# A change to a kernel

A Trainium2 kernel in raw Bass. Each change is traced through the code before it is run; then its result is given, and at the end why.

## The inputs

From the reference program:

~~~python
D_MODEL = 1024
BATCH = 1
SEQ = 256
DEPTH = 1
CHUNK = 64
Q_BLOCK = 128
EPS = 1e-6
D_ATTN = D_MODEL // 2
HEAD_DIM = 64
N_HEADS = D_ATTN // HEAD_DIM
N_IDX_HEADS = 4
IDX_DIM = 64
TOPK_MAX = 256
D_POOL = D_MODEL // 2
POOL_WINDOWS = (2, 4, 8, 16)
N_POOL_GROUPS = len(POOL_WINDOWS)
POOL_GROUP_DIM = D_POOL // N_POOL_GROUPS
N_BRANCH = 2
N_EXPERTS = 32
TOP_K_EXPERTS = 4
D_EXPERT = D_MODEL
SWIGLU_LIMIT = 7.0
SWIGLU_ALPHA = 1.702
_WIDTHS = (D_ATTN, D_ATTN, D_ATTN, N_IDX_HEADS * IDX_DIM, IDX_DIM, N_IDX_HEADS, D_POOL, N_BRANCH * D_MODEL)
D_IN_PROJ = sum(_WIDTHS)
SPLIT_OFFSETS = tuple(int(v) for v in np.cumsum(_WIDTHS)[:-1])
kernel_name = "hybrid_dsa_pool_moe_block"
_drawn_inputs = setup_inputs
def setup_inputs(seed: int = 0) -> dict:
    key = jax.random.key(seed)
    ks = jax.random.split(key, 20)
    f32 = jnp.float32
    nrm = lambda k, shape, s: jax.random.normal(k, shape, f32) * s
    return {
        "x": nrm(ks[0], (BATCH, SEQ, D_MODEL), 1.0),
        "attn_norm_g": 1.0 + nrm(ks[1], (DEPTH, D_MODEL), 0.05),
        "w_in": nrm(ks[2], (DEPTH, D_MODEL, D_IN_PROJ), D_MODEL ** -0.5),
        "q_norm_g": 1.0 + nrm(ks[3], (DEPTH, HEAD_DIM), 0.05),
        "k_norm_g": 1.0 + nrm(ks[4], (DEPTH, HEAD_DIM), 0.05),
        "pool_w": nrm(ks[5], (DEPTH, N_POOL_GROUPS, POOL_GROUP_DIM, POOL_GROUP_DIM), POOL_GROUP_DIM ** -0.5),
        "pool_b": nrm(ks[6], (DEPTH, D_POOL), 0.02),
        "pool_scale": 1.0 + nrm(ks[7], (DEPTH, D_POOL), 0.05),
        "w_branch_attn": nrm(ks[8], (DEPTH, D_ATTN, D_MODEL), D_ATTN ** -0.5),
        "w_branch_pool": nrm(ks[9], (DEPTH, D_POOL, D_MODEL), D_POOL ** -0.5),
        "w_out": nrm(ks[10], (DEPTH, D_MODEL, D_MODEL), D_MODEL ** -0.5),
        "ffn_norm_g": 1.0 + nrm(ks[11], (DEPTH, D_MODEL), 0.05),
        "router_w": nrm(ks[12], (DEPTH, D_MODEL, N_EXPERTS), D_MODEL ** -0.5),
        "router_b": nrm(ks[13], (DEPTH, N_EXPERTS), 0.01),
        "expert_w1": nrm(ks[14], (DEPTH, N_EXPERTS, D_MODEL, 2 * D_EXPERT), D_MODEL ** -0.5),
        "expert_b1": nrm(ks[15], (DEPTH, N_EXPERTS, 2 * D_EXPERT), 0.02),
        "expert_w2": nrm(ks[16], (DEPTH, N_EXPERTS, D_EXPERT, D_MODEL), D_EXPERT ** -0.5),
        "expert_b2": nrm(ks[17], (DEPTH, N_EXPERTS, D_MODEL), 0.02),
    }
def setup_inputs(seed=0):
    import zlib
    import numpy as np
    out = dict(_drawn_inputs(seed))
    spreads = {}
    factors = {'q_norm_g': 4.13, 'k_norm_g': 3.072, 'expert_b1': 5.503, 'expert_b2': 6.362}
    for name, (base, spread) in spreads.items():
        noise = np.random.default_rng([zlib.crc32(name.encode()), seed]).standard_normal(out[name].shape)
        drawn = base * np.exp(spread * noise) if base else spread * noise
        out[name] = __import__('jax').numpy.asarray(drawn.astype(out[name].dtype))
    for name, factor in factors.items():
        out[name] = (out[name] * factor).astype(out[name].dtype)
    return out
~~~

## The kernel

This version passes the check below. Parts that the changes do not touch are left out, as marked.

~~~python
from contextlib import ExitStack
import concourse.bass as bass
from concourse import mybir
F32 = mybir.dt.float32
I32 = mybir.dt.int32
U32 = mybir.dt.uint32
ALU = mybir.AluOpType
ACT = mybir.ActivationFunctionType
AX_X = mybir.AxisListType.X
P = 128
BANK = 512
EPS = 1e-6
# ... lines 13 to 17 left out
TOP_EXPERTS = 4
# ... lines 19 to 21 left out
SLOTS = 64
FIRST_SLOTS = 64
def block_kernel(nc, x, attn_norm_g, w_in, q_norm_g, k_norm_g, pool_w, pool_b, pool_scale,
                 w_branch_attn, w_branch_pool, w_out, ffn_norm_g, router_w, router_b,
                 expert_w1, expert_b1, expert_w2, expert_b2, out):
    _, T, D = x.shape
    HD = q_norm_g.shape[1]
    DA = w_branch_attn.shape[1]
    H = DA // HD
    G = len(POOL_WINDOWS)
    E = router_w.shape[2]
    FE = expert_w2.shape[2]
    IH, ID = 4, 64
    TT = T // P
    KD = D // P
    KA = DA // P
    TOPK = min(TOPK_MAX, T // 4)
    KEYS = [P * (tt + 1) for tt in range(TT)]
    KEY_AT = [0, KEYS[0]]
    KEYS_ALL = sum(KEYS)
    COL_IQ = 3 * DA
    COL_IK = COL_IQ + IH * ID
    COL_IW = COL_IK + ID
    COL_U = COL_IW + IH
    COL_G = COL_U + DA
    W_IDX = COL_U - COL_IQ
# ... lines 48 to 50 left out
    B_WA, B_WP, B_WO = B_G0 + 4, B_G0 + 5, B_G0 + 6
# ... lines 52 to 57 left out
    with ExitStack() as ctx:
        def sb(name, shape, dt=F32):
            return ctx.enter_context(nc.sbuf_tensor(name, shape, dt))
        def sem(name):
            return ctx.enter_context(nc.semaphore(name))
        ring = sb("ring", [P, RING, 2048])
        S0 = SLOT_W1[1]
        def scratch(slot, at, size):
            flat = ring[:, :, :].rearrange("p s n -> p (s n)")
            base = (S0 + slot) * 2048 + at
            return flat[:, base:base + size]
        hT = scratch(0, 0, KD * T).rearrange("p (k t) -> p k t", k=KD)
# ... lines 70 to 72 left out
        attnT = scratch(1, 1024, KA * T).rearrange("p (k t) -> p k t", k=KA)
        qT = scratch(2, 0, KA * T).rearrange("p (k t) -> p k t", k=KA)
        kT = scratch(2, 1024, KA * T).rearrange("p (k t) -> p k t", k=KA)
# ... lines 76 to 78 left out
        mergedT = scratch(5, 0, KD * T).rearrange("p (k t) -> p k t", k=KD)
        probsT = scratch(6, 1024, H * KEYS_ALL)
        iqT = scratch(6, 1024, 2 * T).rearrange("p (b t) -> p b t", b=2)
        ikT = scratch(6, 1536, T)
        relu = scratch(6, 1792, IH * KEYS_ALL).rearrange("p (h n) -> p h n", h=IH)
# ... lines 84 to 101 stand in the diff
        ones = sb("ones", [P, P])
        before = sb("before", [P, P])
        slot_id = sb("slot_id", [P, 2 * SLOTS])
        expert_id = sb("expert_id", [P, TOP_EXPERTS * E])
        slot_fb = expert_id
        rw = sb("rw", [P, KD, E])
        rb = sb("rb", [P, E])
        unselected = work[:, 3, 0:KEYS_ALL]
        vec_rows = sb("vec_rows", [26, P])
        vecs = sb("vecs", [P, 26])
        V_G1, V_G2, V_PB, V_PS, V_QK = 0, 8, 16, 20, 24
        pool_wsb = sb("pool_wsb", [P, G, P])
# ... lines 114 to 124 left out
        rt8 = sb("rt8", [P, TT, 8])
        ri8 = sb("ri8", [P, TT, 8], U32)
        rid = sb("rid", [P, TT, 8])
        rexp = sb("rexp", [P, TT, 8])
        rsum = sb("rsum", [P, TT, 4])
# ... lines 130 to 136 stand in the diff
        bank = [ctx.enter_context(nc.psum_tensor(f"bank{i}", [P, BANK], F32)) for i in range(8)]
        acc = bank[0:4]
        ps_gate, ps_lin, ps_out, ps_gather = bank[4:8]
        x_in = [sem(f"x_in{i}") for i in range(TT)]
        small_in = sem("small_in")
        block_in = [sem(f"block_in{i}") for i in range(N_BLOCKS)]
        b2_in = sem("b2_in")
# ... lines 144 to 165 stand in the diff
                self.eng, self.step, self.n = eng, step, 0
            def link(self, ins):
                self.n += 1
                ins.then_inc(self.step, 1)
                self.eng.wait_ge(self.step, self.n)
# ... lines 171 to 173 left out
        def block_w(i, width, rows=KD):
            return at_block(i)[:, 0:rows * width].rearrange("p (k n) -> p k n", k=rows)
        def heads(ap):
            return ap.rearrange("p (h d) -> p h d", h=H)
        def logit_ps(tt, h):
            if tt == 0:
                return bank[2 + h % 2][:, (h // 2) * P:(h // 2 + 1) * P]
            return bank[(4 if h % 2 == 0 else 0) + h // 4][:, (h // 2 % 2) * T:(h // 2 % 2 + 1) * T]
# ... lines 182 to 185 left out
        PROB_AT = {u: BANK * j + P * i for j, job in enumerate(PROB_JOBS) for i, u in enumerate(job)}
        GATE_BANK = [2, 3, 4, 5]
        def w1_slot(parity, c):
            return ring[:, SLOT_W1[parity] + c, :]
        def w2_slot(c):
            return ring[:, SLOT_W2 + c, :]
        def w1_dram(e, c):
            return expert_w1[0][bass.ds(e, 1), c * P:(c + 1) * P, :].rearrange("a p n -> p (a n)")
        def w2_dram(e, c):
# ... lines 195 to 219 stand in the diff
            for j in range(4):
                mm = pe.transpose(ps_gate[:, j * P:(j + 1) * P], act_e[:, j * P:(j + 1) * P], ident[:, :])
            return mm
        def down(pe, w, c):
            for k in (2 * c, 2 * c + 1):
                at = (k % 4) * P + (k // 4) * SLOTS
                for half in range(2):
                    col = (k % 2) * D + half * BANK
# ... lines 228 to 254 stand in the diff
                sp.dma_start(xs[:, tt, :], x[0, tt * P:(tt + 1) * P, :]).then_inc(x_in[tt], 16)
            def used(i):
                done, n = {B_IDX: (s["iw_ps"], 1), B_K: (s["k_ps"], TT), B_Q: (s["q_ps"], TT), B_V: (s["v_ps"], TT),
                           B_U: (s["uT_ps"], 2), B_WA: (s["branch_ps"], 2 * TT), B_WP: (s["branch_ps"], 2 * TT),
                           B_WO: (s["out_ps"], 2 * TT)}.get(i, (s["gate_ps"], TT * (i - B_G0 + 1)))
                sp.wait_ge(done, n)
            def load_block(i):
                if i == B_IDX:
                    dst, src = block_w(i, W_IDX), w_in[0][:, COL_IQ:COL_U]
                elif i < B_WA:
                    col = {B_K: DA, B_Q: 0, B_V: 2 * DA, B_U: COL_U}.get(i, COL_G + (i - B_G0) * BANK)
                    dst, src = block_w(i, BANK), w_in[0][:, col:col + BANK]
                elif i == B_WA:
                    dst, src = block_w(i, D, KA), w_branch_attn[0]
                elif i == B_WP:
                    dst, src = block_w(i, D, KA), w_branch_pool[0]
                else:
                    half = i - B_WO
                    dst, src = block_w(i, D, KD // 2), w_out[0][half * D // 2:(half + 1) * D // 2, :]
                if i >= POSITIONS:
                    used(i - POSITIONS)
                sp.dma_start(dst, src.rearrange("(k p) n -> p k n", p=P)).then_inc(block_in[i], 16)
            def load_w1(e, parity, c):
                sp.dma_start(w1_slot(parity, c), w1_dram(e, c)).then_inc(w1_in[parity][c], 16)
            def load_w2(e, c):
                sp.dma_start(w2_slot(c).rearrange("p (k n) -> p k n", k=2), w2_dram(e, c)).then_inc(w2_in[c], 16)
            for i in range(N_BLOCKS):
                load_block(i)
                if i == B_IDX:
                    sp.wait_ge(s["vec_row_ok"], 16 * 6)
# ... lines 285 to 297 left out
            sp.wait_ge(s["mergedT_ps"], 2 * TT)
# ... lines 299 to 307 left out
            def w1_of(e, parity):
                for c in range(W1_CHUNKS):
                    if c < W1_CHUNKS - 1:
                        sp.wait_ge(w1_used, e * (W1_CHUNKS - 1) + (c + 3 - 2 * W1_CHUNKS))
                    else:
                        sp.wait_ge(gemm1, e - 1)
                    load_w1(e, parity, c)
            def w2_of(e):
                for c in range(W2_CHUNKS):
                    if c < W2_CHUNKS - 1:
                        sp.wait_ge(w2_used, e * (W2_CHUNKS - 1) + (c + 2 - W2_CHUNKS))
                    else:
                        sp.wait_ge(gemm2, e)
# ... lines 321 to 331 stand in the diff
            sp.wait_ge(s["most_ok"], 1)
            most_reg = sp.value_load(most_i[0:1, 0:1], min_val=0, max_val=T)
            with sp.If(most_reg > FIRST_SLOTS):
                with sp.Fori(0, PASSES) as r:
                    with sp.Fori(0, E) as e:
                        sp.wait_ge(acc_done, (r * E + e) * (2 * TT) + 2 * TT)
                        for c in range(W1_CHUNKS):
                            sp.dma_start(w1_slot(0, c), w1_dram(e, c)).then_inc(f_w, 16)
                        for c in range(W2_CHUNKS):
                            sp.dma_start(w2_slot(c).rearrange("p (k n) -> p k n", k=2), w2_dram(e, c)).then_inc(f_w, 16)
            for j in range(2 * TT):
                tt, cols = j // 2, slice((j % 2) * BANK, (j % 2 + 1) * BANK)
                sp.wait_ge(s["result_ok"], j + 1)
                sp.dma_start(out[0, tt * P:(tt + 1) * P, cols], xs[:, tt, cols]).then_inc(s["stored"], 16)
            sp.wait_ge(s["stored"], 16 * 2 * TT)
        @block.gpsimd
        def _(pool):
            chain = Chain(pool, pool_step)
            chain.link(nc.gpsimd.memset(ident[:, :], 0.0))
            nc.gpsimd.affine_select(out=ident[:, :], in_=ident[:, :], compare_op=ALU.not_equal, fill=1.0,
                                    base=0, pattern=[[-1, P]], channel_multiplier=1).then_inc(s["ident_ok"], 1)
            chain.link(nc.gpsimd.memset(ones[:, :], 1.0))
            nc.gpsimd.affine_select(out=before[:, :], in_=ones[:, :], compare_op=ALU.is_gt, fill=0.0,
                                    base=0, pattern=[[1, P]], channel_multiplier=-1).then_inc(s["consts"], 1)
            nc.gpsimd.iota(slot_id[:, :], [[0, 2], [1, SLOTS]], base=1, channel_multiplier=0,
                           allow_small_or_imprecise_dtypes=True).then_inc(s["consts"], 1)
            nc.gpsimd.iota(expert_id[:, :], [[0, TOP_EXPERTS], [1, E]], base=0, channel_multiplier=0,
                           allow_small_or_imprecise_dtypes=True).then_inc(s["consts"], 1)
            chain.link(nc.gpsimd.iota(inv_count[:, :, :], [[0, G], [1, 16]], base=1, channel_multiplier=0,
                                      allow_small_or_imprecise_dtypes=True))
            for g, w in enumerate(POOL_WINDOWS):
                nc.gpsimd.tensor_scalar_min(inv_count[:, g, :], inv_count[:, g, :], float(w)).then_inc(s["consts"], 1)
            pool.wait_ge(s["uT_sb"], 2)
            pool.wait_ge(s["inv_ok"], 1)
            src = uT
            for j in range(G):
                dst = (sumT, diffT)[j % 2]
# ... lines 369 to 375 left out
                nc.gpsimd.tensor_tensor(diffT[:, j, :], diffT[:, j, :], uT[:, j, :], ALU.subtract).then_inc(s["diff_ok"], 1)
                src = dst
        @block.scalar
        def _(act):
# ... lines 380 to 420 left out
            for tt in range(TT):
                act.wait_ge(s["dots_ps"], tt + 1)
                for r in range(2):
                    src = bank[2 + 2 * tt + r][:, 0:2 * KEYS[tt]].rearrange("p (b n) -> p b n", b=2)
                    dst = relu[:, r:IH:2, KEY_AT[tt]:KEY_AT[tt] + KEYS[tt]]
# ... lines 426 to 459 left out
            for b in range(2):
                act.wait_ge(s["pooled_ps"], b + 1)
                for g in (2 * b, 2 * b + 1):
                    chain.link(nc.scalar.activation(pooledT[:, g, :], bank[b][:, (g % 2) * T:(g % 2 + 1) * T], ACT.Identity,
                                                    bias=vecs[:, V_PB + g:V_PB + g + 1]))
                    nc.scalar.activation(pooledT[:, g, :], pooledT[:, g, :], ACT.Copy,
                                         scale=vecs[:, V_PS + g:V_PS + g + 1]).then_inc(s["pooled_sb"], 1)
            sigmoids(3)
            for j in range(2 * TT):
                act.wait_ge(s["mergedT_ps"], j + 1)
                tt, half = j // 2, j % 2
                nc.scalar.copy(mergedT[:, 4 * half:4 * half + 4, tt * P:(tt + 1) * P],
                               bank[6 + half][:, :].rearrange("p (k t) -> p k t", k=4)).then_inc(s["mergedT_sb"], 1)
            act.wait_ge(s["attn_ps"], TT)
            act.dma_start(b2_all, expert_b2[0]).then_inc(b2_in, 16)
            for tt in range(TT):
                part = stats[:, 1, 2 * tt:2 * tt + 1]
                rms = stats[:, 1, 2 * tt + 1:2 * tt + 2]
                act.wait_ge(s["x1_ok"], 2 * tt + 1)
                chain.link(nc.scalar.activation(hTe, xs[:, tt, 0:BANK], ACT.Square, accum_out=part))
                chain.link(nc.scalar.activation(part, part, ACT.Identity, bias=eps[:, 0:1], scale=1.0 / D))
                for b in range(2 - tt):
                    act.wait_ge(s["x1T_ps"], 2 * tt + b + 1)
                    nc.scalar.copy(x1T[:, 2 * tt + b, :, :], bank[4 + 2 * tt + b][:, :].rearrange("p (k t) -> p k t", k=4)).then_inc(s["x1T_act"], 1)
                act.wait_ge(s["x1_ok"], 2 * tt + 2)
                chain.link(nc.scalar.activation(hTe, xs[:, tt, BANK:D], ACT.Square, accum_out=rms))
                nc.scalar.activation(rms, rms, ACT.Sqrt, bias=part, scale=1.0 / D).then_inc(s["x1_rms"], 1)
                if tt:
                    act.wait_ge(s["weightT_ps"], 1)
                    nc.scalar.copy(weightT[:, 0:P], ps_lin[0:E, 0:P]).then_inc(s["weightT_sb"], 1)
                act.wait_ge(s["rt_top"], tt + 1)
                nc.scalar.activation(rexp[:, tt, 0:TOP_EXPERTS], rt8[:, tt, 0:TOP_EXPERTS], ACT.Exp,
                                     bias=rsum[:, tt, 0:1], accum_out=rsum[:, tt, 1:2]).then_inc(s["rt_exp"], 1)
# ... lines 493 to 519 stand in the diff
            nc.vector.memset(eps[:, :], EPS).then_inc(s["vec_ok"], 1)
            dve.wait_ge(s["vec_ps"], 1)
            nc.vector.tensor_copy(vecs[:, :], ps_out[:, 0:26]).then_inc(s["vec_ok"], 1)
            for tt in range(TT):
                dve.wait_ge(s["x_rms"], tt + 1)
                chain.link(nc.vector.reciprocal(stats[:, 0, TT + tt:TT + tt + 1], stats[:, 0, TT + tt:TT + tt + 1]))
                nc.vector.tensor_scalar(xn[:, tt, :], xs[:, tt, :], stats[:, 0, TT + tt:TT + tt + 1], None, ALU.mult).then_inc(s["x_norm"], 1)
            dve.wait_ge(s["vec_ok"], 2)
            for tt in range(TT):
                dve.wait_ge(s["xT_ps"], 2 * tt + 1)
                gain = vecs[:, V_G1:V_G1 + 4].rearrange("p (k a) -> p k a", a=1).to_broadcast([P, 4, P])
                nc.vector.tensor_tensor(hT[:, 0:4, tt * P:(tt + 1) * P], bank[2 * tt][:, :].rearrange("p (k t) -> p k t", k=4),
                                        gain, ALU.mult).then_inc(s["hT_dve"], 1)
            dve.wait_ge(s["consts"], 3 + G)
            nc.vector.reciprocal(inv_count[:, :, :], inv_count[:, :, :]).then_inc(s["inv_ok"], 1)
            chain.link(nc.vector.tensor_tensor(qk_gain[:, :], vecs[:, V_QK:V_QK + 1], vecs[:, V_QK + 1:V_QK + 2], ALU.mult))
            chain.link(nc.vector.tensor_scalar(qk_gain[:, :], qk_gain[:, :], HD ** -0.5, None, ALU.mult))
            def norm_heads(n, src, dst):
                dve.wait_ge(s["kq_sq"], n + 1)
                nc.vector.tensor_reduce(head_ss[:, n, :], heads(squares), AX_X, ALU.add).then_inc(s["kq_ss"], 1)
                dve.wait_ge(s["kq_rms"], n + 1)
                chain.link(nc.vector.reciprocal(head_ss[:, n, :], head_ss[:, n, :]))
                inv = head_ss[:, n, :].rearrange("p (h a) -> p h a", a=1).to_broadcast([P, H, HD])
                nc.vector.tensor_tensor(heads(dst), heads(src), inv, ALU.mult).then_inc(s["kq_norm"], 1)
            for tt in range(TT):
                norm_heads(tt, bank[tt][:, :], kn[:, tt, :])
            dve.wait_ge(s["iw_sb"], 1)
            for tt in range(TT):
                keys = slice(KEY_AT[tt], KEY_AT[tt] + KEYS[tt])
                dve.wait_ge(s["relu_ok"], 2 * tt + 2)
# ... lines 550 to 574 left out
                nc.vector.tensor_scalar(neg_max[:, tt, :], max_l[:, tt, :], -1.0, None, ALU.mult).then_inc(s["negmax"], 1)
            dve.wait_ge(small_in, 16 * 7)
            gain = vecs[:, V_G2:V_G2 + KD].rearrange("p (k a) -> p k a", a=1).to_broadcast([P, KD, E])
# ... lines 578 to 583 left out
                nc.vector.tensor_tensor(heads(attn[:, tt, :]), heads(bank[tt][:, :]), inv, ALU.mult).then_inc(s["attn_ok"], 1)
            for tt in range(TT):
                dve.wait_ge(s["attnT_ps"], tt + 1)
                nc.vector.tensor_copy(attnT[:, :, tt * P:(tt + 1) * P], bank[6 + tt][:, :].rearrange("p (k t) -> p k t", k=KA)).then_inc(s["attnT_sb"], 1)
            dve.wait_ge(s["gate_sb"], 4 * TT)
            for j in range(2 * TT):
                tt, half = j // 2, j % 2
# ... lines 591 to 596 left out
                nc.vector.tensor_tensor(merged[:, tt, cols], merged[:, tt, cols], g_p, ALU.add).then_inc(s["merge_ok"], 1)
            def add_out(j):
                tt, half = j // 2, j % 2
                cols = slice(half * BANK, (half + 1) * BANK)
                dve.wait_ge(s["out_ps"], j + 1)
                nc.vector.tensor_tensor(xs[:, tt, cols], xs[:, tt, cols], bank[j][:, :], ALU.add).then_inc(s["x1_ok"], 1)
            hot = onehot[:, 0, :].rearrange("p (k e) -> p k e", k=TOP_EXPERTS)
            weighted = onehot[:, 1, :].rearrange("p (k e) -> p k e", k=TOP_EXPERTS)
            def choose(tt):
# ... lines 606 to 609 left out
                nc.vector.scalar_tensor_tensor(out=logit[:, tt, :], in0=bank[7 - tt][:, 0:E],
                                               scalar=rstd, in1=rb[:, :], op0=ALU.mult, op1=ALU.add).then_inc(s["logits2_read"], 1)
# ... lines 612 to 615 left out
                ids = rid[:, tt, 0:TOP_EXPERTS].rearrange("p (k a) -> p k a", a=1).to_broadcast([P, TOP_EXPERTS, E])
                chain.link(nc.vector.tensor_tensor(hot, expert_id[:, :].rearrange("p (k e) -> p k e", k=TOP_EXPERTS), ids, ALU.is_equal))
                nc.vector.tensor_reduce(chosen[:, tt, :], onehot[:, 0, :].rearrange("p (k e) -> p e k", k=TOP_EXPERTS), AX_X, ALU.add).then_inc(s["rt_ok"], 1)
                nc.vector.tensor_scalar(rsum[:, tt, 0:1], rt8[:, tt, 0:1], -1.0, None, ALU.mult).then_inc(s["rt_top"], 1)
                nc.vector.tensor_scalar(xn[:, tt, :], xs[:, tt, :], rstd, None, ALU.mult).then_inc(s["x1n_ok"], 1)
            def weigh(tt):
                dve.wait_ge(s["rt_exp"], tt + 1)
                chain.link(nc.vector.reciprocal(rsum[:, tt, 2:3], rsum[:, tt, 1:2]))
                share = rexp[:, tt, 0:TOP_EXPERTS].rearrange("p (k a) -> p k a", a=1).to_broadcast([P, TOP_EXPERTS, E])
                chain.link(nc.vector.scalar_tensor_tensor(out=weighted, in0=hot, scalar=rsum[:, tt, 2:3], in1=share, op0=ALU.mult, op1=ALU.mult))
                nc.vector.tensor_reduce(weight[:, tt, :], onehot[:, 1, :].rearrange("p (k e) -> p e k", k=TOP_EXPERTS), AX_X, ALU.add).then_inc(s["weight_ok"], 1)
            def locate(tt):
                dve.wait_ge(s["place_ps"], tt + 1)
                nc.vector.scalar_tensor_tensor(out=place[:, tt, :], in0=ps_gate[:, tt * E:(tt + 1) * E], scalar=1.0,
                                               in1=chosen[:, tt, :], op0=ALU.add, op1=ALU.mult).then_inc(s["place_ok"], 1)
                dve.wait_ge(s["place_ok"], tt + 1)
                nc.vector.tensor_scalar(pick[:, tt, :], slot_id[:, 0:SLOTS], place[:, tt, 0:1], None, ALU.is_equal).then_inc(s["first_pick"], 1)
# ... lines 633 to 637 left out
            dve.wait_ge(s["x1T_ps"], 2 * TT)
            nc.vector.tensor_copy(x1T[:, 3, :, :], bank[7][:, :].rearrange("p (k t) -> p k t", k=4)).then_inc(s["x1T_dve"], 1)
            locate(0)
            choose(1)
            locate(1)
# ... lines 643 to 660 stand in the diff
                dve.wait_ge(gate_ok, e + 1)
                dve.wait_ge(lin_ok, e + 1)
                nc.vector.scalar_tensor_tensor(out=lin_e, in0=lin_e, scalar=1.0, in1=gate_e, op0=ALU.add,
                                               op1=ALU.mult).then_inc(half_ok, 1)
                dve.wait_ge(half_ok, e + 1)
# ... lines 666 to 680 stand in the diff
                expert(2 * i + 2, 0)
            expert(E - 3, 1)
            expert(E - 2, 0, more2=False)
            expert(E - 1, 1, more=False)
            most_reg = dve.value_load(most_i[0:1, 0:1], min_val=0, max_val=T)
# ... lines 686 to 701 stand in the diff
                        dve.wait_ge(f_gate, n + 1)
                        dve.wait_ge(f_lin, n + 1)
                        nc.vector.scalar_tensor_tensor(out=lin_e, in0=lin_e, scalar=1.0, in1=gate_e, op0=ALU.add,
                                                       op1=ALU.mult).then_inc(f_half, 1)
                        dve.wait_ge(f_half, n + 1)
                        dve.wait_ge(f_sig, n + 1)
                        nc.vector.tensor_tensor(act_e, lin_e, sig_e, ALU.mult).then_inc(f_glu, 1)
                dve.wait_ge(acc_done, 2 * TT * (PASSES * E + 1))
            for j in range(2 * TT):
                tt, half = j // 2, j % 2
                cols = slice(half * BANK, (half + 1) * BANK)
                dve.wait_ge(acc_done, j + 1)
                nc.vector.tensor_tensor(xs[:, tt, cols], xs[:, tt, cols], acc[j][:, :], ALU.add).then_inc(s["result_ok"], 1)
        @block.tensor
        def _(pe):
            pe.wait_ge(s["ident_ok"], 1)
            pe.wait_ge(s["vec_row_ok"], 16 * 6)
            pe.transpose(ps_out[:, 0:26], vec_rows[:, :], ident[0:26, 0:26]).then_inc(s["vec_ps"], 1)
            for tt in range(TT):
                pe.wait_ge(s["x_norm"], tt + 1)
                for b in range(2):
                    for j in range(4):
                        mm = pe.transpose(bank[2 * tt + b][:, j * P:(j + 1) * P], xn[:, tt, (4 * b + j) * P:(4 * b + j + 1) * P], ident[:, :])
                    mm.then_inc(s["xT_ps"], 1)
            pe.wait_ge(s["hT_dve"], TT)
            pe.wait_ge(s["hT_act"], 4 * TT)
            pe.wait_ge(s["vec_ok"], 2)
# ... lines 729 to 733 left out
            mm.then_inc(s["idx_ps"], 1)
# ... lines 735 to 753 left out
            for tt in range(TT):
                for b in range(2):
                    for r in range(2):
                        rows = slice(ID * r, ID * (r + 1))
# ... lines 758 to 768 left out
            for n in range(2 * TT):
                src, dst, done = (kn, bank[n], s["kT_ps"]) if n < TT else (qn, bank[4 + n], s["qT_ps"])
# ... lines 771 to 777 left out
            for tt in range(TT):
                for h in range(H):
                    rows = slice(HD * (h % 2), HD * (h % 2 + 1))
# ... lines 781 to 802 left out
            def attend(tt):
                for h in range(H):
                    for kb in range(tt + 1):
                        at = PROB_AT[(tt, h, kb)]
# ... lines 807 to 843 left out
            def branches(j):
                tt, half = j // 2, j % 2
# ... lines 846 to 853 left out
            def transpose_merged(tt):
                for half in range(2):
# ... lines 856 to 858 left out
                    else:
                        pe.wait_ge(s["attnT_sb"], TT)
                    for j in range(4):
                        mm = pe.transpose(bank[6 + half][:, j * P:(j + 1) * P], merged[:, tt, (4 * half + j) * P:(4 * half + j + 1) * P], ident[:, :])
                    mm.then_inc(s["mergedT_ps"], 1)
            def project_out(tt, half):
                pe.wait_ge(s["mergedT_sb"], 2 * tt + 2)
# ... lines 866 to 869 left out
                mm.then_inc(s["out_ps"], 1)
            def transpose_x1(tt, b):
                pe.wait_ge(s["x1_ok"], 2 * tt + b + 1)
# ... lines 873 to 875 left out
            def route(tt):
                for k in range(KD):
                    if k == 0:
                        pe.wait_ge(s["x1T_act"], 2 + tt)
                    if tt and k == KD // 2:
                        pe.wait_ge(s["x1T_dve"], 1)
                    mm = pe.matmul(bank[7 - tt][:, 0:E], x1T[:, 2 * tt + k // 4, k % 4, :], rw[:, k, :], start=(k == 0), stop=(k == KD - 1))
                mm.then_inc(s["logits2_ps"], 1)
            def place_tokens(tt):
                pe.wait_ge(s["rt_ok"], tt + 1)
                for at, w in (((0, before), (E, ones), (2 * E, ones)), ((E, before), (2 * E, ones)))[tt]:
                    mm = pe.matmul(ps_gate[:, at:at + E], w[:, :], chosen[:, tt, :], start=(tt == 0 and at == 0),
                                   stop=True, skip_group_check=True)
                mm.then_inc(s["place_ps"], 1)
            def transpose_weight(tt):
                pe.wait_ge(s["weight_ok"], tt + 1)
                pe.transpose((ps_gather if tt else ps_lin)[0:E, tt * P:(tt + 1) * P], weight[:, tt, :], ident[:, :]).then_inc(s["weightT_ps"], 1)
# ... lines 893 to 901 stand in the diff
            branches(3)
            for i in (B_WO, B_WO + 1):
                pe.wait_ge(block_in[i], 16)
            pe.wait_ge(s["pooled_sb"], G)
            project_out(0, 0)
            transpose_merged(1)
            project_out(0, 1)
            pe.wait_ge(s["merge_ok"], 2 * TT)
# ... lines 910 to 913 left out
            pe.wait_ge(s["mergedT_sb"], 2 * TT)
# ... lines 915 to 917 left out
            pe.wait_ge(s["consts"], 3 + G)
# ... lines 919 to 921 left out
            transpose_x1(1, 1)
            route(1)
            pe.wait_ge(s["weightT_sb"], 1)
            pe.wait_ge(b2_in, 16)
            start_acc(0)
# ... lines 927 to 941 stand in the diff
                    mm = up(pe, w1_slot(parity, k), k)
                    if k < W1_CHUNKS - 1:
                        mm.then_inc(w1_used, 1)
# ... lines 945 to 968 stand in the diff
                    if c < W2_CHUNKS - 1:
                        mm.then_inc(w2_used, 1)
                mm.then_inc(gemm2, 1)
            expert(0, 0, 1, first=True)
            with pe.Fori(0, E // 2 - 1) as i:
                expert(2 * i + 1, 1, i + 1)
# ... lines 975 to 988 stand in the diff
                    for k in range(W1_CHUNKS):
                        mm = up(pe, w1_slot(0, k), k)
                    mm.then_inc(f_g1, 1)
                    pe.wait_ge(f_glu, n + 1)
                    transpose_act(pe).then_inc(f_actT, 1)
                    pe.wait_ge(f_actTs, n + 1)
# ... lines 995 to 1002 stand in the diff
_OUTS = [((1, 256, 1024), "float32")]
def kernel(**inputs):
    import numpy as _np
    import concourse.bacc as _bacc
    from concourse import mybir as _mybir
# ... lines 1008 to 1020 left out
~~~

## The check

Each version is built for the chip and then run in the instruction-level simulator with its race detector on. The run must end, and the outputs must be finite and agree with the reference within bounds. A version can fail by a data race, a semaphore race, a deadlock, NaN or inf, wrong values, a read of memory that it has not written, or a refusal by the build. The simulator fills memory that was never written with NaN and refuses most reads of bytes that still belong to an earlier tile.

## Change 1, to the kernel above

~~~diff
--- before.py
+++ after.py
@@ -84,18 +84,20 @@
         score = scratch(7, 1280, KEYS_ALL)
         xs = sb("xs", [P, TT, D])
         xn = sb("xn", [P, TT, D])
-        work = sb("work", [P, 7, BANK])
+        work = sb("work", [P, 8, BANK])
         squares, diffT, pooledT, v = (work[:, 0], work[:, 1:3], work[:, 3:5], work[:, 5:7])
         diffT = diffT.rearrange("p a (b t) -> p (a b) t", b=2)
         pooledT = pooledT.rearrange("p a (b t) -> p (a b) t", b=2)
         uT = xn[:, 0, :].rearrange("p (g t) -> p g t", g=G)
         sumT = xn[:, 1, :].rearrange("p (g t) -> p g t", g=G)
         x1T = work[:, 1:5].rearrange("p a (b t) -> p a b t", b=4)
-        hTe, act_e, gate_e, sig_e, lin_e, actT_e, out_e = (work[:, i] for i in range(7))
+        hTe, act_e, gate_e, sig_e, lin_e, actT_e = (work[:, i] for i in range(6))
+        rows_e = lin_e
+        out_pair = work[:, 6:8]
         b2_all = work[0:E, 5:7, :].rearrange("p a n -> p (a n)")
         pick = sb("pick", [P, TT, SLOTS])
         put = sb("put", [P, TT, 2 * SLOTS])
-        putT = sb("putT", [P, 2, TT * P])
+        putT = sb("putT", [P, TT * P])
         bias_pick = sb("bias_pick", [P, 4, SLOTS])
         b1_rows = sb("b1_rows", [P, BANK])
         ident = sb("ident", [P, P])
@@ -130,7 +132,7 @@
         onehot = sb("onehot", [P, 2, TOP_EXPERTS * E])
         chosen = sb("chosen", [P, TT, E])
         weight = sb("weight", [P, TT, E])
-        weightT = sb("weightT", [E, T])
+        weightT = pool_wsb[0:E, 0:2, :].rearrange("p g d -> p (g d)")
         place = sb("place", [P, TT, E])
         most = sb("most", [1, 8])
         most_i = sb("most_i", [1, 8], I32)
@@ -144,22 +146,20 @@
         w1_in = [[sem(f"w1_in{p}_{c}") for c in range(W1_CHUNKS)] for p in range(2)]
         w2_in = [sem(f"w2_in{c}") for c in range(W2_CHUNKS)]
         w1_used, w2_used = sem("w1_used"), sem("w2_used")
-        names = """consts inv_ok ident_ok vec_row_ok vec_ps vec_ok x_sq x_rms x_norm xT_ps hT_dve hT_act
-            idx_ps iw_ps idx_sb iw_sb k_ps q_ps kq_sq kq_ss kq_rms kq_norm dots_ps relu_ok topk_done
-            mask_ok v_ps v_sb kT_ps kT_sb qT_ps qT_sb qk_gain_ok logit_ps masked negmax prob_ok uT_ps uT_sb sum_ok
-            gate_ps gate_sb probT_ps probT_sb attn_ps rden_ok attn_ok attnT_ps attnT_sb diff_ok
-            pooled_ps pooled_sb branch_ps merge_ok mergedT_ps mergedT_sb out_ps x1_ok x1_sq x1_rms
+        names = """consts inv_ok ident_ok vec_row_ok vec_ps vec_ok x_rms x_norm xT_ps hT_dve hT_act
+            idx_ps iw_ps idx_sb iw_sb k_ps q_ps kq_sq kq_ss kq_rms kq_norm dots_ps relu_ok             mask_ok v_ps v_sb kT_ps kT_sb qT_ps qT_sb logit_ps masked negmax prob_ok uT_ps uT_sb             gate_ps gate_sb probT_ps probT_sb attn_ps attn_ok attnT_ps attnT_sb diff_ok
+            pooled_ps pooled_sb branch_ps merge_ok mergedT_ps mergedT_sb out_ps x1_ok x1_rms
             x1n_ok x1T_ps x1T_act x1T_dve rw_ok logits2_ps rt_top rt_exp rt_ok weight_ok logits2_read weightT_ps weightT_sb first_pick place_ps
-            place_ok most_ok acc_init result_ok stored bias_ok""".split()
+            place_ok most_ok result_ok stored bias_ok""".split()
         s = {n: sem(n) for n in names}
         dve_step, act_step, pool_step = sem("dve_step"), sem("act_step"), sem("pool_step")
         pick_ok, gathered, hTe_ok, gemm1, gate_ok, sig_ok, half_ok, glu_ok = (
             sem(n) for n in "pick_ok gathered hTe_ok gemm1 gate_ok sig_ok half_ok glu_ok".split())
-        put_ps, put_sb, actT_ps, actT_sb, gemm2, out_ok, scattered, lin_ok = (
-            sem(n) for n in "put_ps put_sb actT_ps actT_sb gemm2 out_ok scattered lin_ok".split())
+        put_ok, put_ps, put_sb, actT_ps, actT_sb, gemm2, out_ok, out2_ok, lin_ok, rows_ok, rowsT_ps = (
+            sem(n) for n in "put_ok put_ps put_sb actT_ps actT_sb gemm2 out_ok out2_ok lin_ok rows_ok rowsT_ps".split())
         acc_done = sem("acc_done")
-        f_w, f_pick, f_ps, f_hT, f_g1, f_gate, f_sig, f_lin, f_half, f_glu, f_actT, f_actTs, f_g2, f_out, f_slot, f_mm = (
-            sem("f_" + n) for n in "w pick ps hT g1 gate sig lin half glu actT actTs g2 out slot mm".split())
+        f_w, f_pick, f_ps, f_hT, f_g1, f_gate, f_sig, f_lin, f_half, f_glu, f_actT, f_actTs, f_g2, f_out, f_ids, f_rows, f_rowsT = (
+            sem("f_" + n) for n in "w pick ps hT g1 gate sig lin half glu actT actTs g2 out ids rows rowsT".split())
         block = ctx.enter_context(nc.Block())
         class Chain:
             def __init__(self, eng, step):
@@ -195,25 +195,30 @@
             return expert_w2[0][bass.ds(e, 1), c * 2 * P:(c + 1) * 2 * P, :].rearrange(
                 "a (k p) n -> p (a k) n", p=P)
         PASSES = -(-(T - FIRST_SLOTS) // SLOTS)
+        AHEAD = 3
         PASS_DMAS = W1_CHUNKS + W2_CHUNKS
-        def gather(pe):
-            for k in range(KD):
-                for tt in range(TT):
-                    mm = pe.matmul(ps_gather[:, k * SLOTS:(k + 1) * SLOTS], xn[:, tt, k * P:(k + 1) * P],
-                                   pick[:, tt, :], start=(tt == 0), stop=(tt == TT - 1))
+        def gather(pe, tt):
+            for half in range(2):
+                mm = pe.matmul(ps_gather[SLOTS * half:SLOTS * (half + 1), :], pick[:, tt, :],
+                               xn[:, tt, half * BANK:(half + 1) * BANK], start=(tt == 0), stop=(tt == TT - 1))
             return mm
-        def transpose_put(pe, dst=ps_lin[:, 0:T]):
-            for tt in range(TT):
-                mm = pe.transpose(dst[:, tt * P:(tt + 1) * P], put[:, tt, :], ident[:, :])
+        def transpose_rows(pe):
+            for j in range(4):
+                mm = pe.transpose(ps_gather[:, j * P:(j + 1) * P], rows_e[:, j * P:(j + 1) * P], ident[:, :])
+            return mm
+        def transpose_put(pe):
+            for tt in range(TT):
+                mm = pe.transpose(ps_out[:, tt * P:(tt + 1) * P], put[:, tt, :], ident[:, :])
             return mm
         def up_bias(pe):
             for q in range(4):
                 dst = (ps_gate, ps_lin)[q // 2][SLOTS * (q % 2):SLOTS * (q % 2 + 1), :]
                 pe.matmul(dst, bias_pick[:, q, :], b1_rows[:, :], start=True, stop=False)
         def up(pe, w, k):
+            at = (k % 4) * P + (k // 4) * SLOTS
             for q in range(4):
                 dst = (ps_gate, ps_lin)[q // 2][SLOTS * (q % 2):SLOTS * (q % 2 + 1), :]
-                mm = pe.matmul(dst, hTe[:, k * SLOTS:(k + 1) * SLOTS], w[:, q * BANK:(q + 1) * BANK],
+                mm = pe.matmul(dst, hTe[:, at:at + SLOTS], w[:, q * BANK:(q + 1) * BANK],
                                start=False, stop=(k == KD - 1))
             return mm
         def transpose_act(pe):
@@ -228,27 +233,31 @@
                     mm = pe.matmul(ps_out[SLOTS * half:SLOTS * (half + 1), :], actT_e[:, at:at + SLOTS],
                                    w[:, col:col + BANK], start=(k == 0), stop=(k == 2 * W2_CHUNKS - 1))
             return mm
-        def scatter(pe, buf, done=None):
+        def scatter(pe, rows, done=None):
             for tt in range(TT):
                 for half in range(2):
-                    rows = slice(SLOTS * half, SLOTS * (half + 1))
-                    mm = pe.matmul(acc[2 * tt + half][:, :], putT[rows, buf, tt * P:(tt + 1) * P], out_e[rows, :],
+                    mm = pe.matmul(acc[2 * tt + half][:, :], putT[rows, tt * P:(tt + 1) * P], out_pair[rows, half, :],
                                    start=False, stop=True, skip_group_check=True)
                     if done is not None:
                         mm.then_inc(done, 1)
-        def build_picks(ids, e):
-            for tt in range(TT):
-                nc.vector.tensor_scalar(pick[:, tt, :], ids[:, 0:SLOTS], place[:, tt, bass.ds(e, 1)], None, ALU.is_equal)
+        def build_pick(ids, e):
+            for tt in range(TT):
+                last = nc.vector.tensor_scalar(pick[:, tt, :], ids[:, 0:SLOTS], place[:, tt, bass.ds(e, 1)], None, ALU.is_equal)
+            return last
+        def build_put(ids, e):
+            for tt in range(TT):
                 last = nc.vector.tensor_scalar(put[:, tt, :], ids[:, :], place[:, tt, bass.ds(e, 1)],
                                                weight[:, tt, bass.ds(e, 1)], ALU.is_equal, ALU.mult)
             return last
         def build_bias_pick(e):
             one = ident[:, :].rearrange("p (q e) -> p q e", q=4)[:, :, bass.ds(e, 1)]
             return nc.vector.tensor_copy(bias_pick[:, :, :], one.to_broadcast([P, 4, SLOTS]))
-        def gathered_out():
-            gain = vecs[:, V_G2:V_G2 + KD].rearrange("p (k a) -> p k a", a=1).to_broadcast([P, KD, SLOTS])
-            return nc.vector.tensor_tensor(hTe.rearrange("p (k n) -> p k n", k=KD),
-                                           ps_gather[:, :].rearrange("p (k n) -> p k n", k=KD), gain, ALU.mult)
+        def rowsT_out():
+            gain = vecs[:, V_G2:V_G2 + KD].rearrange("p (h j a) -> p j h a", h=2, a=1).to_broadcast([P, 4, 2, SLOTS])
+            return nc.vector.tensor_tensor(hTe.rearrange("p (j h n) -> p j h n", j=4, h=2),
+                                           ps_gather[:, :].rearrange("p (j h n) -> p j h n", j=4, h=2), gain, ALU.mult)
+        def halves(parity):
+            return slice(SLOTS * parity, SLOTS * (parity + 1))
         @block.sync
         def _(sp):
             for tt in range(TT):
@@ -321,11 +330,16 @@
                     load_w2(e, c)
             w1_of(2, 0)
             w2_of(1)
-            with sp.Fori(0, E // 2 - 2) as i:
+            with sp.Fori(0, AHEAD) as i:
                 w1_of(2 * i + 3, 1)
                 w2_of(2 * i + 2)
                 w1_of(2 * i + 4, 0)
                 w2_of(2 * i + 3)
+            with sp.Fori(AHEAD, E // 2 - 2) as i:
+                w2_of(2 * i + 2)
+                w1_of(2 * i + 3, 1)
+                w2_of(2 * i + 3)
+                w1_of(2 * i + 4, 0)
             w2_of(E - 2)
             w1_of(E - 1, 1)
             w2_of(E - 1)
@@ -493,27 +507,42 @@
                 if tt == 0:
                     nc.scalar.activation(stats[:, 0, 0:1], eps[:, 0:1], ACT.Sqrt).then_inc(act_step, 1)
                     chain.n += 1
+            act.wait_ge(gathered, 1)
+            nc.scalar.copy(rows_e, ps_gather[:, :]).then_inc(rows_ok, 1)
             act.wait_ge(s["weightT_ps"], 2)
             nc.scalar.copy(weightT[:, P:T], ps_gather[0:E, P:T]).then_inc(s["weightT_sb"], 1)
-            def expert(e):
+            def expert(e, parity, last=False):
                 act.wait_ge(gate_ok, e + 1)
                 nc.scalar.activation(sig_e, gate_e, ACT.Sigmoid, scale=SWIGLU_ALPHA).then_inc(sig_ok, 1)
+                act.wait_ge(put_ps, e + 1)
+                nc.scalar.copy(putT[halves(parity), :], ps_out[halves(parity), 0:T]).then_inc(put_sb, 1)
+                if not last:
+                    act.wait_ge(gathered, e + 2)
+                    act.wait_ge(glu_ok, e + 1)
+                    nc.scalar.copy(rows_e, ps_gather[:, :]).then_inc(rows_ok, 1)
                 act.wait_ge(actT_ps, e + 1)
                 nc.scalar.copy(actT_e, ps_gate[:, :]).then_inc(actT_sb, 1)
                 act.wait_ge(gemm2, e + 1)
-                nc.scalar.copy(out_e, ps_out[:, :]).then_inc(out_ok, 1)
-            with act.Fori(0, E) as e:
-                expert(e)
+                nc.scalar.copy(out_pair[halves(parity), 0, :], ps_out[0:SLOTS, :]).then_inc(out_ok, 1)
+            with act.Fori(0, E // 2 - 1) as i:
+                expert(2 * i, 0)
+                expert(2 * i + 1, 1)
+            expert(E - 2, 0)
+            expert(E - 1, 1, last=True)
             act.wait_ge(s["most_ok"], 1)
             most_reg = act.value_load(most_i[0:1, 0:1], min_val=0, max_val=T)
             with act.If(most_reg > FIRST_SLOTS):
                 with act.Fori(0, PASSES * E) as n:
+                    act.wait_ge(f_ps, n + 1)
+                    nc.scalar.copy(putT[halves(0), :], ps_out[halves(0), 0:T])
+                    nc.scalar.copy(rows_e, ps_gather[:, :]).then_inc(f_rows, 1)
                     act.wait_ge(f_gate, n + 1)
                     nc.scalar.activation(sig_e, gate_e, ACT.Sigmoid, scale=SWIGLU_ALPHA).then_inc(f_sig, 1)
                     act.wait_ge(f_actT, n + 1)
                     nc.scalar.copy(actT_e, ps_gate[:, :]).then_inc(f_actTs, 1)
                     act.wait_ge(f_g2, n + 1)
-                    nc.scalar.copy(out_e, ps_out[:, :]).then_inc(f_out, 1)
+                    for half in range(2):
+                        nc.scalar.copy(out_pair[halves(0), half, :], ps_out[halves(half), :]).then_inc(f_out, 1)
         @block.vector
         def _(dve):
             chain = Chain(dve, dve_step)
@@ -643,18 +672,14 @@
             chain.link(nc.vector.tensor_reduce(most[0:1, 0:1], ps_gate[0:1, 2 * E:3 * E], AX_X, ALU.max))
             nc.vector.tensor_copy(most_i[0:1, 0:1], most[0:1, 0:1]).then_inc(s["most_ok"], 1)
             build_bias_pick(0).then_inc(s["bias_ok"], 1)
-            dve.wait_ge(gathered, 1)
-            gathered_out().then_inc(hTe_ok, 1)
             weigh(1)
-            nc.vector.tensor_scalar(slot_fb[:, :], slot_id[:, :], float(FIRST_SLOTS - SLOTS), None, ALU.add).then_inc(f_slot, 1)
-            dve.wait_ge(s["weight_ok"], TT)
-            for tt in range(TT):
-                nc.vector.tensor_scalar(put[:, tt, :], slot_id[:, :], place[:, tt, 0:1], weight[:, tt, 0:1],
-                                        ALU.is_equal, ALU.mult).then_inc(pick_ok, 1)
-            dve.wait_ge(put_ps, 1)
-            nc.vector.tensor_copy(putT[:, 0, :], ps_out[:, T:2 * T]).then_inc(put_sb, 1)
-            build_picks(slot_id, 1).then_inc(pick_ok, 1)
-            def expert(e, buf, more=True, more2=True):
+            nc.vector.tensor_scalar(slot_fb[:, :], slot_id[:, :], float(FIRST_SLOTS - SLOTS), None, ALU.add).then_inc(f_ids, 1)
+            def following(e, more=True):
+                dve.wait_ge(rowsT_ps, e + 1)
+                rowsT_out().then_inc(hTe_ok, 1)
+                if more:
+                    build_pick(slot_id, e + 1).then_inc(pick_ok, 1)
+            def expert(e, parity, more=True, more2=True):
                 dve.wait_ge(gemm1, e + 1)
                 nc.vector.tensor_scalar(gate_e, ps_gate[:, :], SWIGLU_LIMIT, None, ALU.min).then_inc(gate_ok, 1)
                 nc.vector.tensor_scalar(lin_e, ps_lin[:, :], SWIGLU_LIMIT, -SWIGLU_LIMIT, ALU.min, ALU.max).then_inc(lin_ok, 1)
@@ -666,15 +691,15 @@
                 dve.wait_ge(sig_ok, e + 1)
                 nc.vector.tensor_tensor(act_e, lin_e, sig_e, ALU.mult).then_inc(glu_ok, 1)
                 if more:
-                    following(e + 1, 1 - buf, more2)
-            def following(e, buf, more):
-                dve.wait_ge(gathered, e + 1)
-                gathered_out().then_inc(hTe_ok, 1)
-                build_bias_pick(e).then_inc(s["bias_ok"], 1)
-                dve.wait_ge(put_ps, e + 1)
-                nc.vector.tensor_copy(putT[:, buf, :], ps_lin[:, 0:TT * P]).then_inc(put_sb, 1)
-                if more:
-                    build_picks(slot_id, e + 1).then_inc(pick_ok, 1)
+                    build_bias_pick(e + 1).then_inc(s["bias_ok"], 1)
+                    following(e + 1, more2)
+                    dve.wait_ge(put_ps, e + 1)
+                    build_put(slot_id, e + 1).then_inc(put_ok, 1)
+                dve.wait_ge(gemm2, e + 1)
+                nc.vector.tensor_copy(out_pair[halves(parity), 1, :], ps_out[SLOTS:P, :]).then_inc(out2_ok, 1)
+            following(0)
+            dve.wait_ge(s["weight_ok"], TT)
+            build_put(slot_id, 0).then_inc(put_ok, 1)
             expert(0, 0)
             with dve.Fori(0, E // 2 - 2) as i:
                 expert(2 * i + 1, 1)
@@ -686,16 +711,16 @@
             with dve.If(most_reg > FIRST_SLOTS):
                 with dve.Fori(0, PASSES) as r:
                     dve.wait_ge(acc_done, r * (2 * TT * E) + 2 * TT)
-                    nc.vector.tensor_scalar(slot_fb[:, :], slot_fb[:, :], float(SLOTS), None, ALU.add).then_inc(f_mm, 1)
+                    nc.vector.tensor_scalar(slot_fb[:, :], slot_fb[:, :], float(SLOTS), None, ALU.add).then_inc(f_ids, 1)
                     with dve.Fori(0, E) as e:
                         n = r * E + e
-                        dve.wait_ge(f_mm, r + 1)
+                        dve.wait_ge(f_ids, r + 2)
                         dve.wait_ge(acc_done, n * (2 * TT) + 2 * TT)
                         build_bias_pick(e)
-                        build_picks(slot_fb, e).then_inc(f_pick, 1)
-                        dve.wait_ge(f_ps, n + 1)
-                        nc.vector.tensor_copy(putT[:, 0, :], ps_lin[:, 0:TT * P])
-                        gathered_out().then_inc(f_hT, 1)
+                        build_pick(slot_fb, e)
+                        build_put(slot_fb, e).then_inc(f_pick, 1)
+                        dve.wait_ge(f_rowsT, n + 1)
+                        rowsT_out().then_inc(f_hT, 1)
                         dve.wait_ge(f_g1, n + 1)
                         nc.vector.tensor_scalar(gate_e, ps_gate[:, :], SWIGLU_LIMIT, None, ALU.min).then_inc(f_gate, 1)
                         nc.vector.tensor_scalar(lin_e, ps_lin[:, :], SWIGLU_LIMIT, -SWIGLU_LIMIT, ALU.min, ALU.max).then_inc(f_lin, 1)
@@ -893,9 +918,6 @@
             def start_acc(j):
                 return pe.matmul(acc[j][:, :], weightT[:, (j // 2) * P:(j // 2 + 1) * P], b2_all[:, (j % 2) * BANK:(j % 2 + 1) * BANK],
                                  start=True, stop=True, skip_group_check=True)
-            def bring(e):
-                pe.wait_ge(pick_ok, e + 2)
-                gather(pe).then_inc(gathered, 1)
             for j in range(3):
                 branches(j)
             transpose_merged(0)
@@ -927,15 +949,13 @@
             place_tokens(1)
             for tt in range(TT):
                 pe.wait_ge(s["first_pick"], tt + 1)
-                for k in range(KD):
-                    mm = pe.matmul(ps_gather[:, k * SLOTS:(k + 1) * SLOTS], xn[:, tt, k * P:(k + 1) * P],
-                                   pick[:, tt, :], start=(tt == 0 and k == 0), stop=True, skip_group_check=True)
+                mm = gather(pe, tt)
             mm.then_inc(gathered, 1)
+            pe.wait_ge(rows_ok, 1)
+            transpose_rows(pe).then_inc(rowsT_ps, 1)
             def expert(e, parity, w1_round, first=False, last=False):
                 pe.wait_ge(hTe_ok, e + 1)
                 pe.wait_ge(s["bias_ok"], e + 1)
-                if not first:
-                    pe.wait_ge(put_sb, e + 1)
                 up_bias(pe)
                 for k in range(W1_CHUNKS):
                     pe.wait_ge(w1_in[parity][k], w1_round * 16)
@@ -945,24 +965,27 @@
                 mm.then_inc(gemm1, 1)
                 if first:
                     transpose_weight(1)
-                    pe.wait_ge(pick_ok, 2)
-                    transpose_put(pe, ps_out[:, T:2 * T]).then_inc(put_ps, 1)
                     pe.wait_ge(s["weightT_sb"], 2)
                     for j in range(1, 2 * TT):
                         mm = start_acc(j)
-                    mm.then_inc(s["acc_init"], 1)
-                else:
+                elif parity == 0:
                     pe.wait_ge(out_ok, e)
-                    scatter(pe, 1 - parity)
+                    pe.wait_ge(out2_ok, e)
+                    scatter(pe, slice(0, P))
+                pe.wait_ge(put_ok, e + 1)
+                transpose_put(pe).then_inc(put_ps, 1)
                 if not last:
-                    bring(e + 1)
+                    pe.wait_ge(pick_ok, e + 1)
+                    for tt in range(TT):
+                        mm = gather(pe, tt)
+                    mm.then_inc(gathered, 1)
                 pe.wait_ge(glu_ok, e + 1)
                 transpose_act(pe).then_inc(actT_ps, 1)
                 if not last:
-                    transpose_put(pe).then_inc(put_ps, 1)
+                    pe.wait_ge(rows_ok, e + 2)
+                    transpose_rows(pe).then_inc(rowsT_ps, 1)
+                pe.wait_ge(put_sb, e + 1)
                 pe.wait_ge(actT_sb, e + 1)
-                if first:
-                    pe.wait_ge(put_sb, 1)
                 for c in range(W2_CHUNKS):
                     pe.wait_ge(w2_in[c], e * 16 + 16)
                     mm = down(pe, w2_slot(c), c)
@@ -975,14 +998,19 @@
                 expert(2 * i + 2, 0, i + 2)
             expert(E - 1, 1, E // 2, last=True)
             pe.wait_ge(out_ok, E)
-            scatter(pe, 1, acc_done)
+            pe.wait_ge(out2_ok, E)
+            scatter(pe, slice(0, P), acc_done)
             pe.wait_ge(s["most_ok"], 1)
             most_reg = pe.value_load(most_i[0:1, 0:1], min_val=0, max_val=T)
             with pe.If(most_reg > FIRST_SLOTS):
                 with pe.Fori(0, PASSES * E) as n:
                     pe.wait_ge(f_pick, n + 1)
                     transpose_put(pe)
-                    gather(pe).then_inc(f_ps, 1)
+                    for tt in range(TT):
+                        mm = gather(pe, tt)
+                    mm.then_inc(f_ps, 1)
+                    pe.wait_ge(f_rows, n + 1)
+                    transpose_rows(pe).then_inc(f_rowsT, 1)
                     pe.wait_ge(f_hT, n + 1)
                     up_bias(pe)
                     pe.wait_ge(f_w, n * (16 * PASS_DMAS) + 16 * PASS_DMAS)
@@ -995,8 +1023,8 @@
                     for c in range(W2_CHUNKS):
                         mm = down(pe, w2_slot(c), c)
                     mm.then_inc(f_g2, 1)
-                    pe.wait_ge(f_out, n + 1)
-                    scatter(pe, 0, acc_done)
+                    pe.wait_ge(f_out, n * 2 + 2)
+                    scatter(pe, halves(0), acc_done)
 _INS = ["x", "attn_norm_g", "w_in", "q_norm_g", "k_norm_g", "pool_w", "pool_b", "pool_scale", "w_branch_attn",
         "w_branch_pool", "w_out", "ffn_norm_g", "router_w", "router_b", "expert_w1", "expert_b1", "expert_w2",
         "expert_b2"]
~~~

### Trace

**1. The diff, hunk by hunk.**
- `work` grows from 7 to 8 rows. `rows_e` aliases `lin_e` (row 4), `out_pair` is rows 6 and 7, and `putT` shrinks to `[P, TT*P]`.
- `weightT` moves into `pool_wsb[0:E, 0:2]`.
- Semaphores: some names go; `put_ok`, `out2_ok`, `rows_ok`, `rowsT_ps`, `f_ids`, `f_rows`, `f_rowsT` come in.
- `gather` now makes `[slots, D]` in `ps_gather`. `transpose_rows` turns it back into `ps_gather`. `transpose_put` writes `ps_out[:, 0:T]` (bank 6) instead of `ps_lin`.
- `scatter` contracts over 128 rows (two experts); `build_pick` and `build_put` are split; `rowsT_out` replaces `gathered_out`.
- Sync: loads split at `AHEAD = 3`, with another order afterwards.
- Scalar: copies `rows_e`, `putT` halves, and `out_pair[.., 0, :]`.
- Vector: `following`, `build_put`, and `out_pair[.., 1, :]` with `out2_ok`.
- Tensor: first gather, `expert`, final scatter and fallback reordered.

**2. Aliases before the expert loop.** `x1T` is `work[:, 1:5]`, so `rows_e` overlays its last row. The first write is `nc.scalar.copy(rows_e, ps_gather[:, :])` after `act.wait_ge(gathered, 1)`. PE issues `route(1)` before those gathers, and the Trainium skill's TensorE page says matmuls complete in program order, so `x1T` has been read. `b2_all` covers rows 5 and 6; `actT_e` is first written after `actT_ps` 1, and `out_pair` row 6 after `gemm2` 1, both behind every `start_acc` on PE. The first `weightT` copy follows `weightT_ps` 1, which PE reaches after the pooling products that fill `pooled_ps`. These aliases are ordered.

**3. Gather, rows and hTe.** Each gather half writes 64 partitions at 0 or 64 of `ps_gather`, with `start=(tt == 0)`. The halves occupy different quadrants, so one start does not clear the other's bits. After `rows_ok`, `transpose_rows` overwrites the bank. Column `j*P + h*64 + n` of the transpose holds dimension block `4h + j`; `rowsT_out` uses `(h j a) -> p j h a` for the gain, and `up` reads `(k % 4) * P + (k // 4) * SLOTS`. For k = 5 that is 128 + 64, meaning j = 1, h = 1: consistent.

`rows_e` also shares bytes with `lin_e`. ACT writes `rows_e` for expert e+1 after `glu_ok` e+1, the last read of `lin_e`. DVE rewrites `lin_e` after `gemm1` e+2, by which time PE has finished `transpose_rows`. This is ordered on both sides.

**4. Can the cycle of waits stall at e = 0?** DVE gets `rowsT_ps` 1, raises `hTe_ok` 1 and `pick_ok` 1, then `put_ok` 1. PE finishes up(0), raises `gemm1` 1, transposes weights (`weigh(1)` precedes), gets `weightT_sb` 2 from ACT, transposes put (`put_ps` 1), and gathers (`gathered` 2). DVE raises `glu_ok` 1. ACT has `sig_ok`, then `put_sb` 1, then `rows_ok` 2, then `actT_sb` 1. PE transposes act, then rows (`rowsT_ps` 2), then runs down(0) and raises `gemm2` 1. No cycle is seen.

The sync order: in the second loop `w2_of(2i+2)` waits up to `gemm2` 2i+2, which needs w1 of 2i+1 and w2 of 2i+1, both issued earlier. It advances.

**5. Scatter pairing.** At e = 2 (parity 0) PE waits `out_ok` 2 and `out2_ok` 2, then scatters experts 0 and 1 from the two partition halves. At e = 30 experts 28 and 29 go; the final scatter takes 30 and 31 with four `acc_done` increments. ACT rewrites `putT` half 0 for e = 2 after `put_ps` 3, which follows that scatter. `out_pair` is rewritten after `gemm2` 3, later still. The pairing holds.

**6. Who reads `ps_out` when `transpose_put` overwrites it?** This bank now serves two purposes. `down` for expert e−1 fills all 128 partitions and raises `gemm2` to e. Two readers follow:
- ACT: `act.wait_ge(gemm2, e + 1)`, then `nc.scalar.copy(out_pair[halves(parity), 0, :], ps_out[0:SLOTS, :])` with `out_ok`.
- DVE: `dve.wait_ge(gemm2, e + 1)`, then the copy of `ps_out[SLOTS:P, :]` with `out2_ok`.

In PE's expert e, the waits on `out_ok` and `out2_ok` stand only under `elif parity == 0`. For odd e, does some other wait before `transpose_put(pe)` cover the readers? Take e = 1:
- `hTe_ok` 2 comes from DVE `following(1)` inside expert(0), before DVE's `gemm2` 1 wait.
- `bias_ok` 2 comes even earlier in the same body.
- `w1_in[1][k]` comes from sync, whose waits in front of it do not cover the output copies.
- The `first` branch is not taken, and neither is `parity == 0`.
- `put_ok` 2 comes from `build_put(slot_id, 1)` in DVE expert(0), which precedes `dve.wait_ge(gemm2, 1)` and the `ps_out` copy.

So when `put_ok` reaches 2, neither copy need have run. PE can issue down(0), then up(1), then `transpose_put` into `ps_out[:, 0:256]` with nothing tying it to ACT's or DVE's read of expert 0's output.

**7. Could a later wait help, or the same-engine order?** `put_sb` 2 on ACT does follow `out_ok` 1 in ACT's queue, but PE waits for it after `transpose_put`; moreover ACT produces it only after `put_ps` 2. `glu_ok` 2 follows DVE's copy, but PE also waits on it after the transpose. Thirty-two up matmuls stand between in time, so values may usually survive, yet time is not an order. The Trainium skill's PSUM page says that a TensorE write beside a ScalarE or VectorE access to one bank and quadrant is a collision, so the pair needs a semaphore. The same gap recurs at e = 3, 5, ..., 31, the last included: there too only `put_ok` 32 is waited.

At even e the gap is closed by the two waits in front of `scatter`.

**8. Remaining places.** In the fallback, PE waits `f_out` n*2 + 2 and then scatters, and DVE raises `f_pick` only after `acc_done`, so the next `transpose_put` is behind both copies. `f_ids` counts one before the branch plus r + 1, matching `r + 2`. `weightT` columns P:T reach PE through `weightT_sb` 2 before the next gather overwrites `ps_gather`. The operands are legal: PSUM is touched only by PE, ACT and DVE, and each DVE instruction takes one PSUM tensor. Copies from partitions 0–63 to 64–127 start on quadrant boundaries. Arithmetic over the pairs is right, so no certain wrong value appears.

**9. Weighing.** The one fault found is the unordered PE write to `ps_out` at odd experts against ACT's and DVE's output copies. No wait chain connects them on any schedule, and it is met first at e = 1. A race detector that works by ordering should report it even if timing hides it. The forecast is a data race on `ps_out`.

Verdict before the run: it fails with a data race (chance of passing: 8 in 100).

### Result

The version failed with a data race.

~~~text
PsumBankConflict: PSUM bank conflict (core 0): PE WRITE(bank6) and the earlier Activation READ(bank6) both use PSUM bank 6, partitions 0-31, and nothing orders them: the earlier instruction is Activation instruction #111 and engine PE is only synchronized with Activation instructions through #110.
Prior Instruction I-920 : ACT TensorCopy wait:S[gemm2]>=R[Activation_tmp_906] out=[dt.float32@work_set+3072:[[4096, 64], [1, 512]]] in=[dt.float32@bank6_set:[[512, 64], [1, 512]]]  update:S[out_ok]++1
Current Instruction I-2186 :  PE Matmult wait:S[put_ok]>=R[PE_tmp_2133] out=[dt.float32@bank6_set:[[512, 128], [1, 128]]] in=[dt.float32@ident_set:[[128, 128], [1, 128]], dt.float32@put_set:[[256, 128], [1, 128]]] start_tensor_calc=True stop_tensor_calc=True is_transpose=True tile_size=(128, 128) tile_position=(0, 0) 
~~~

## Trying a fix

Step 6 found this fault. Bank 6 is `ps_out`: the ACT read I-920 with `out_ok` is the output copy, and the PE write I-2186 waiting on `put_ok` is `transpose_put` at an odd expert. Both output waits must cover odd experts; only `scatter` belongs to parity 0.

~~~diff
--- before.py
+++ after.py
@@ -969,8 +969,9 @@
                     for j in range(1, 2 * TT):
                         mm = start_acc(j)
-                elif parity == 0:
+                else:
                     pe.wait_ge(out_ok, e)
                     pe.wait_ge(out2_ok, e)
-                    scatter(pe, slice(0, P))
+                    if parity == 0:
+                        scatter(pe, slice(0, P))
                 pe.wait_ge(put_ok, e + 1)
                 transpose_put(pe).then_inc(put_ps, 1)
~~~

Each expert after the first now waits for e copies by ACT and e by DVE before it overwrites `ps_out`. Those copies need only `gemm2` e and earlier events, so the added waits close no cycle, and the counts match those of even experts. No space is added. The remaining risk is a second race behind the first, in the fallback or on an alias; the printed orderings there appear sound, so a pass is likely. Chance of passing: 88 in 100.

The patched version passed the check.

The pass bears out the missing order on `ps_out` and shows no second fault that the check can see; the patched version was not run on a chip. The patch cures the fault. The race with DVE's copy was never reported, and no run tested its wait alone. At odd experts the transpose, and the gather behind it, give up their overlap with the output copies. At even experts the same two waits must stay in front of `scatter`, which reads `out_pair`.

## Why change 1 failed

The rule is an ordering test: a PE write to a PSUM bank needs a chain of waits from every earlier reader on another engine that touches a quadrant of the bank that the write touches; `transpose_put` writes all four. The Trainium skill's PSUM page says that a TensorE write meeting a read in one bank and quadrant raises an error and returns wrong data.

Before the change, `pe.wait_ge(out_ok, e)` stood under `else` for every expert but the first, and the loop's transposes of `put` went to `ps_lin`.

On a chip the up-projection matmuls between `down` and the transpose likely let the copies finish, but nothing guarantees it; not run.

The trace in hindsight. Step 6 decided it, by tracing e = 1 and finding that when `put_ok` reaches 2 neither reader of `ps_out` need have run. One loose claim: step 7 says of e = 31 that "only `put_ok` 32 is waited"; PE also waits for `hTe_ok` 32, `bias_ok` 32 and `w1_in` before the transpose, though none of them orders the copies. Step 2's claim on the pooling products rests on left-out lines. The first result confirms the ACT pair; no message names the DVE pair. The patched version keeps the waits, pairing and aliases that steps 2 to 5 and 8 went through, and it passed with them.

To carry over. When a change makes a wait conditional, as with a scatter done every second expert, and also moves another write into the buffer that the wait guarded, check on the skipped trips that some other wait covers every reader of that PSUM bank in the quadrants written.
